# A change to a kernel

A Trainium2 kernel in raw Bass. Each change is traced through the code before it is run; then its result is given, and at the end why.

## The inputs

From the reference program:

~~~python
D_MODEL = 1024
BATCH = 1
SEQ = 256
DEPTH = 2
D_FF = 2816
RET_HEADS = 4
RET_QK_DIM = 128
RET_V_DIM = 128
RET_CHUNK = 128
MLA_HEADS = 8
MLA_NOPE = 64
MLA_ROPE = 32
MLA_V = 64
Q_LORA = 256
KV_LORA = 128
Q_BLOCK = 128
ROPE_THETA = 10000.0
EPS = 1e-6
RET_Q_W = RET_HEADS * RET_QK_DIM
RET_V_W = RET_HEADS * RET_V_DIM
IN_SPLITS = [RET_Q_W, RET_Q_W, RET_V_W, RET_V_W, Q_LORA, KV_LORA, MLA_ROPE]
IN_WIDTH = sum(IN_SPLITS)
IN_OFFSETS = list(np.cumsum(IN_SPLITS)[:-1])
MIX_WIDTH = RET_HEADS * RET_V_DIM + MLA_HEADS * MLA_V
DEPTH_2 = 1
GRID_W = 64
ATTN_HEADS = 8
ATTN_KV_HEADS = 2
GQA_GROUP = ATTN_HEADS // ATTN_KV_HEADS
HEAD_DIM = 64
ROPE_AXIS_DIM = HEAD_DIM // 2
HGRN_HEADS = 4
HGRN_DK = 128
HGRN_DV = 128
HGRN_CHUNK = 32
HGRN_SCALE = HGRN_DK ** -0.5
N_GROUPS = 4
EXPERTS_PER_GROUP = 8
N_EXPERTS = N_GROUPS * EXPERTS_PER_GROUP
TOP_K = 2
D_EXPERT = 512
ATTN_Q_W = ATTN_HEADS * HEAD_DIM
ATTN_KV_W = ATTN_KV_HEADS * HEAD_DIM
HGRN_K_W = HGRN_HEADS * HGRN_DK
def setup_inputs(seed=0):
    out = dict(first_inputs(seed))
    for name, value in second_inputs(seed + 1).items():
        if name != "x":
            out[name + "_2"] = value
    return out
def setup_inputs(seed=0):
    import zlib
    import numpy as np
    out = dict(_drawn_inputs(seed))
    spreads = {}
    factors = {'ret_head_norm': 3.318,
     'q_lat_norm': 7.483,
     'kv_lat_norm': 6.282,
     'qn_nope': 5.081,
     'qn_rope': 8.0,
     'kn_nope': 8.0,
     'kn_rope': 8.0,
     'g_mix_2': 3.902,
     'q_norm_2': 8.0,
     'k_norm_2': 8.0,
     'hgrn_norm_2': 18.97,
     'lb_fwd_2': 3.49,
     'lb_bwd_2': 3.903,
     'b_router_group_2': 30.456,
     'b_router_expert_2': 64.0,
     'g_ffn_2': 8.0,
     'w_router_group_2': 3.465,
     'w_router_expert_2': 3.402,
     'w_exp_gate_2': 3.228,
     'w_exp_up_2': 3.019,
     'w_exp_down_2': 3.013}
    for name, (base, spread) in spreads.items():
        noise = np.random.default_rng([zlib.crc32(name.encode()), seed]).standard_normal(out[name].shape)
        drawn = base * np.exp(spread * noise) if base else spread * noise
        out[name] = __import__('jax').numpy.asarray(drawn.astype(out[name].dtype))
    for name, factor in factors.items():
        out[name] = (out[name] * factor).astype(out[name].dtype)
    return out
~~~

## The kernel

This version passes the check below. Parts that the changes do not touch are left out, as marked.

~~~python
import math
from contextlib import ExitStack
import numpy as np
import concourse.bass as bass
from concourse import mybir
ACT = mybir.ActivationFunctionType
ALU = mybir.AluOpType
F32 = mybir.dt.float32
F32R = mybir.dt.float32r
I32 = mybir.dt.int32
AX = mybir.AxisListType.X
P = 128
D = 1024
S = 256
T = S // P
KC = D // P
# ... lines 17 to 25 left out
RH, RD = 4, 128
MH, NOPE, ROPE = 8, 64, 32
QD = NOPE + ROPE
LAT = 384
NF = RD // 2 + ROPE // 2
MLA_SCALE = QD ** -0.5
AH, AKV, AD = 8, 2, 64
GH, GD, GC = 4, 128, 32
# ... lines 34 to 44 left out
def constants():
    lg = np.log(1.0 - 2.0 ** (-5.0 - np.arange(RH, dtype=np.float64)))
    m, c = np.arange(P)[:, None, None], np.arange(S)[None, None, :]
    rel = (c - m).astype(np.float64)
    decay = np.where(rel >= 0, np.exp(np.maximum(rel, 0) * lg[None, :, None]), 0.0) * RD ** -0.5
    keep = np.where(np.arange(P)[:, None] >= np.arange(P)[None, :], 0.0, -1e30)
    mask = np.concatenate([keep, np.zeros((P, P)), keep], axis=1)
    inv = [1.0 / (np.float32(10000.0) ** (np.arange(0, d, 2, dtype=np.float32) / np.float32(d))) for d in (RD, ROPE)]
    freq = np.broadcast_to(np.concatenate(inv).astype(np.float32), (P, NF))
    ids = [np.repeat(np.arange(S // 64), 64), np.tile(np.arange(64), S // 64)]
    fr = np.float32(10000.0) ** (-np.arange(0, AD // 2, 2, dtype=np.float32) / np.float32(AD // 2))
    angle = np.concatenate([i.astype(np.float32)[:, None] * fr for i in ids], axis=1)
    axial = np.stack([np.cos(angle), np.sin(angle)]).reshape(2, T, P, AD // 2).transpose(2, 0, 1, 3)
# ... lines 58 to 66 left out
    before = np.triu(np.ones((P, P)), 1)
# ... lines 68 to 73 left out
def program(nc, a, out, stages):
    with ExitStack() as ctx:
        def sb(name, shape, dt=F32):
            return ctx.enter_context(nc.sbuf_tensor(name, shape, dt))
        def sem(name):
            return ctx.enter_context(nc.semaphore(name))
        base = (nc.sbuf_base + 31) // 32 * 32
        KB = 1024
        def at(name, shape, kb, dt=F32):
            return nc.alloc_sbuf_tensor_at(name, shape, dt, offset=base + int(kb * KB))
        raw = at("raw", [P, 2, 3, 2 * HALF], 0)
        whi = at("whi", [P, SLOTS, HALF], 48, F32R)
        wlo = at("wlo", [P, SLOTS, HALF], 72, F32R)
        x = at("x", [P, T, D], 96)
        xn = at("xn", [P, T, D], 104)
        hhi = at("hhi", [P, KC, S], 112, F32R)
        hlo = at("hlo", [P, KC, S], 120, F32R)
        gain = at("gain", [P, D], 128)
        gr = at("gr", [P, 2, S], 128)
        rb = at("rb", [P, T, P], 130)
        rcol = at("rcol", [P, S], 206)
        gcols = at("gcols", [P, len(NORMS), KC], 207)
        nr = at("nr", [P, 3, T], 207.25)
        th = at("th", [P, 2, S], 132)
        sg = at("sg", [P, 2, S], 134)
        act_f = at("act_f", [P, 2, S], 136)
        act_hi = at("act_hi", [P, 2, S], 138, F32R)
        act_lo = at("act_lo", [P, 2, S], 140, F32R)
        y = at("y", [P, T, D], 142)
        qkT = at("qkT", [P, 2, RH, S], 150)
        rows = at("rows", [P, 2, T, RH * RD], 158)
        v = at("v", [P, T, RH * RD], 166)
        gg = at("gg", [P, T, RH * RD], 170)
        scT = at("scT", [P, RH, 3 * P], 174)
        lat_hi = at("lat_hi", [P, 3, S], 180, F32R)
        lat_lo = at("lat_lo", [P, 3, S], 183, F32R)
        q = at("q", [P, T, MH * QD], 186)
        kvs = at("kvs", [P, T, MH * P], 132)
        b4 = at("b4", [P, T, CB], 104)
        latn = at("latn", [P, T, LAT], 107.5)
        krn = at("krn", [P, T, ROPE], 110.5)
        krt = at("krt", [P, T, ROPE], 110.75)
        tmp = at("tmp", [P, T, RH * RD], 142)
        sq = at("sq", [P, T, 2 * LAT], 158)
        sqq = at("sqq", [P, T, MH * QD], 104)
        sqk = at("sqk", [P, T, MH * NOPE], 120)
        kf = at("kf", [P, T, MH * QD], 174)
        qrt = at("qrt", [P, T, MH * ROPE], 124)
# ... lines 122 to 136 left out
        g_v = at("g_v", [P, T, GH * GD], 172)
        g_ksr = [at(f"g_ksr{d}", [P, T, GH * GD], 176 + 4 * d) for d in range(2)]
        g_aT = [at(f"g_aT{d}", [P, T, GH * P], 184 + 4 * d) for d in range(2)]
        NST = 3
        state = at("state", [P, NST, GH * GD], 104)
        reach = at("reach", [P, 2, P], 110, I32)
        g_64 = at("g_64", [P, 2, AD], 128)
        aqkv = at("aqkv", [P, T, 768], 192.5)
        axial = at("axial", [P, 2, T, AD // 2], 198.5)
        g_hn = at("g_hn", [P, GD], 199)
        g_g = at("g_g", [P, T, GH * GD], 199.5)
# ... lines 148 to 153 left out
        aT_q = at("aT_q", [P, AH, S], 148)
        aT_k = at("aT_k", [P, AKV, S], 156)
# ... lines 156 to 158 left out
        yy = at("yy", [P, T, D], 104)
        gate = [at(f"gate{c}", [P, T, 512], 132 + 4 * c) for c in range(4)]
        merged = at("merged", [P, T, D], 176)
        h_sq = at("h_sq", [P, T, 512], 184)
        ident = at("ident", [P, P], 192)
        decay = at("decay", [P, RH, S], 192.5)
        causal = at("causal", [P, 3 * P], 196.5)
        cos_r = at("cos_r", [P, T, RD // 2], 198)
        sin_r = at("sin_r", [P, T, RD // 2], 198.5)
        cos_m = at("cos_m", [P, T, ROPE // 2], 199)
        sin_m = at("sin_m", [P, T, ROPE // 2], 199.125)
        g_ret = at("g_ret", [P, RH * RD], 199.25)
# ... lines 171 to 173 left out
        small = at("small", [P, 6, 64], 203.5)
        expert_gu = [at(f"expert_gu{e}", [P, KC, Q, 2 * P], kb) for e, kb in enumerate((0, 48, 142))]
        expert_dn = [at(f"expert_dn{e}", [P, FK, D], kb + 32) for e, kb in enumerate((0, 48, 142))]
# ... lines 177 to 186 left out
        cum = at("cum", [P, NE + 1], 124.25, I32)
        one = at("one", [P, T, 12], 124.5)
        diag = at("diag", [P, 8, P], 126)
        y_sb = at("y_sb", [P, D // Q], 136)
# ... lines 191 to 205 left out
        pos_i = at("pos_i", [P, T], 205, I32)
        ang = at("ang", [P, T, NF], 142)
        turns = at("turns", [P, T, NF], 143)
        freq = at("freq", [P, NF], 144)
        sums = at("sums", [P, 2, MH, T], 205.25)
        bank = [ctx.enter_context(nc.psum_tensor(f"bank{i}", [P, 512], F32)) for i in range(8)]
        Y = bank[0:4]
        GU = bank[4:6]
        TR = [bank[6], bank[7], bank[4], bank[5]]
        raw_landed = [[sem(f"raw_landed{p}{j}") for j in range(3)] for p in range(2)]
        hi_ready = sem("hi_ready")
        lo_ready = sem("lo_ready")
        split_used = sem("split_used")
        x_loaded = sem("x_loaded")
        consts_loaded = sem("consts_loaded")
# ... lines 221 to 226 stand in the diff
        gr_ready = sem("gr_ready")
        hq_ready = sem("hq_ready")
        x_ready = sem("x_ready")
        squares_ready = sem("squares_ready")
        xn_ready = sem("xn_ready")
        tr_ready = sem("tr_ready")
        hhi_ready = sem("hhi_ready")
        hlo_ready = sem("hlo_ready")
        th_ready = sem("th_ready")
        sg_ready = sem("sg_ready")
        actf_ready = sem("actf_ready")
        acthi_ready = sem("acthi_ready")
        actlo_ready = sem("actlo_ready")
# ... lines 240 to 272 left out
        aqk_ready = sem("aqk_ready")
# ... lines 274 to 355 left out
        plan = []
        b0, m0 = 0, SLOTS - 1
        moe = stages[-1][0] == "moe"
        for st in stages[:-1] if moe else stages:
            nb = {"ffn": BATCH_FFN, "mid": BATCH_MID, "mix2": BATCH_MIX2}[st[0]]
            plan.append((st, b0, m0))
            b0, m0 = b0 + nb, m0 + 6 * nb
        def batches(i):
            return {"ffn": BATCH_FFN, "mid": BATCH_MID, "mix2": BATCH_MIX2}[plan[i][0][0]]
        def halves(d):
            return [(0, GC // 2), (GC // 2, GC)][::-1 if d else 1]
        def layer(st):
            return 0 if st[0] in ("mix2", "moe") else st[1]
        def kind_index(i):
            return sum(plan[k][0][0] == plan[i][0][0] for k in range(i))
        def turned(i, j=0):
            done = sum({"ffn": KC, "mid": KC + 4, "mix2": KC + 8}[plan[k][0][0]] for k in range(i))
# ... lines 373 to 419 left out
        def last_use(i, k):
            st, b, m = plan[i]
            if st[0] != "ffn":
# ... lines 423 to 426 left out
        def landed_view(par, st, job, half):
            r = raw[:, par, job % 3, :]
            if st[0] == "ffn":
# ... lines 430 to 434 left out
        MID_HALF = [n for _, n in mid_jobs(0)]
        MIX2_HALF = [n for _, n in mix2_jobs()] if "w_in_2" in a else None
# ... lines 437 to 445 left out
        def _(sp):
# ... lines 447 to 454 left out
            def ffn_batch(i, par, cols, wait):
                _, l, n = plan[i][0]
                wg, wu, wd = (a[f"ffn{n}_w_{w}"] for w in ("gate", "up", "down"))
                for j in range(3):
# ... lines 459 to 463 left out
                    else:
                        src = wd[l, bass.ds(cols * 2 * P, 2 * P), :].rearrange("(h p) n -> p h n", p=P)
                        dst = raw[:, par, j, :].rearrange("p (h n) -> p h n", n=D)
# ... lines 467 to 477 left out
            for i, (st, b, m) in enumerate(plan):
                before = [None if i == 0 else last_use(i - 1, batches(i - 1) - 2 + k) for k in range(2)]
                if st[0] == "ffn":
# ... lines 481 to 502 left out
            if moe:
# ... lines 504 to 509 left out
                sp.wait_ge(tr_ready, turned(last, 2) + 4)
                expert(2, 2, None)
                sp.wait_ge(x_ready, 4 * last + 4)
                expert(1, 1, None)
                sp.wait_ge(cum_ready, 1)
                with sp.Fori(0, NE // RING - 1) as r:
                    for j in range(RING):
                        expert(r * RING + (RING + j), j, sp.value_load(cum[0:1, bass.ds(r * RING + (j + 1), 1)],
                                                                       min_val=1, max_val=MAXB))
                for e in range(NE // RING * RING, NE):
                    expert(e, e % RING, sp.value_load(cum[0:1, e - RING + 1:e - RING + 2], min_val=1, max_val=MAXB))
            sp.wait_ge(x_ready, 4 * len(stages))
            sp.dma_start(out[0].rearrange("(t p) d -> p t d", p=P), x[:]).then_inc(stored, 16)
            sp.wait_ge(stored, 16)
# ... lines 524 to 535 stand in the diff
                    for d in range(2):
                        nc.gpsimd.memset(g_aT[d][:], 0.0).then_inc(zero_ready, 1)
# ... lines 538 to 543 stand in the diff
                    last_mid = i
                    l = st[1]
                    for dst, src in [
                        (g_ret[:], a["ret_head_norm"][l:l + 1].rearrange("a h d -> a (h d)")),
                        (g_lat[:, 0:S], a["q_lat_norm"][l:l + 1, :]), (g_lat[:, S:LAT], a["kv_lat_norm"][l:l + 1, :]),
                        (g_q[:, 0:NOPE], a["qn_nope"][l:l + 1, :]), (g_q[:, NOPE:QD], a["qn_rope"][l:l + 1, :]),
# ... lines 550 to 559 stand in the diff
                    (b_router[:, 0:NG], a["b_router_group_2"][0:1, :].broadcast_to([P, NG])),
                    (b_router[:, NG:], a["b_router_expert_2"][0:1, :].broadcast_to([P, NE])),
# ... lines 562 to 567 stand in the diff
                act.wait_ge(raw_landed[par][job % 3], value)
                if not (isinstance(m, int) and m < SLOTS):
                    act.wait_ge(split_used, OPEN + m - (SLOTS - 1))
                src = landed_view(par, st, job, half)
                nc.scalar.activation(slot_view(whi, slot, src), src, ACT.Copy).then_inc(hi_ready, inc)
            def norm_columns(i):
                if i == 0:
                    act.wait_ge(gcols_loaded, 16)
                for k in range(KC):
                    act.wait_ge(tr_ready, turned(i) + k // 2 * 2 + 2)
                    nc.scalar.activation(hhi[:, k, :], bank[4 + k // 2][:, (k % 2) * S:(k % 2 + 1) * S], ACT.Identity,
                                         scale=gcols[:, i, k:k + 1]).then_inc(hhi_ready, 1)
            def norm_square(i, t):
                act.wait_ge(x_ready, 4 * i + 2 * t - 2) if i else act.wait_ge(x_loaded, 32)
                nc.scalar.activation(xn[:, t, :], x[:, t, :], ACT.Square,
                                     accum_out=small[:, 0, t:t + 1]).then_inc(squares_ready, 1)
# ... lines 584 to 597 left out
            def ffn(i):
# ... lines 599 to 632 left out
            def mixer(i):
# ... lines 634 to 639 left out
                for t in range(T):
                    nc.scalar.activation(b4[:, t, :], bank[t][:, 0:CB], ACT.Identity, scale=nr[:, 0, t:t + 1]).then_inc(b4_ready, 1)
                for t in range(T):
                    nc.scalar.activation(sq[:, t, 0:CB], bank[t][:, 0:CB], ACT.Square, scale=nr[:, 0, t:t + 1]).then_inc(b4sq_ready, 1)
# ... lines 644 to 651 left out
                for t in range(T):
                    nc.scalar.activation(v[:, t, :], bank[2 + t][:], ACT.Identity, scale=nr[:, 0, t:t + 1]).then_inc(v_ready, 1)
                splits(17)
                act.wait_ge(split_used, OPEN + mid_pos(i, 9, 1) + 1)
                for t in range(T):
                    nc.scalar.activation(gg[:, t, :], bank[t][:], ACT.Tanh, scale=nr[:, 2, t:t + 1]).then_inc(gth_ready, 1)
# ... lines 658 to 681 left out
                for t in range(T):
                    nc.scalar.activation(sqk[:, t, :].rearrange("p (h c) -> p h c", c=NOPE),
                                         kvs[:, t, :].rearrange("p (h c) -> p h c", c=P)[:, :, 0:NOPE],
# ... lines 685 to 693 left out
                for h in range(MH):
                    for t in range(T):
                        w = slice(0, P) if t == 0 else slice(P, 3 * P)
                        nc.scalar.activation(prob[:, h, w], prob[:, h, w], ACT.Exp, scale=MLA_SCALE,
                                             bias=small[:, 2, 2 * h + t:2 * h + t + 1],
# ... lines 699 to 701 left out
            def mixer2(i):
# ... lines 703 to 706 left out
                def decays(d):
                    act.wait_ge(gr_ready, 22 * kinds("ffn") + 4 * d + 4)
# ... lines 709 to 722 left out
                def gates(c):
                    product(15 + 2 * c)
                    for t in range(T):
                        nc.scalar.activation(gate[c][:, t, :], bank[6 + t][:], ACT.Tanh, scale=nr[:, 2, t:t + 1]).then_inc(gate_th_ready, 1)
# ... lines 727 to 748 left out
                for t in range(T):
                    nc.scalar.activation(g_v[:, t, :], bank[4 + t][:], ACT.Identity, scale=nr[:, 0, t:t + 1]).then_inc(v2_ready, 1)
                splits(21)
                product(9)
                for t in range(T):
                    nc.scalar.activation(aqkv[:, t, 0:512], bank[6 + t][:], ACT.Identity, scale=nr[:, 0, t:t + 1]).then_inc(aq2_ready, 1)
# ... lines 755 to 758 left out
                for t in range(T):
                    nc.scalar.activation(aqkv[:, t, 512:768], bank[4 + t][:, 0:S], ACT.Identity, scale=nr[:, 0, t:t + 1]).then_inc(aq2_ready, 1)
# ... lines 761 to 763 left out
                for t in range(T):
                    nc.scalar.activation(g_g[:, t, :], bank[6 + t][:], ACT.Tanh, scale=nr[:, 2, t:t + 1]).then_inc(hgth_ready, 1)
# ... lines 766 to 780 left out
                for g in range(6):
# ... lines 782 to 784 left out
                    dst = aT_q[0:AD, 4 * e:4 * e + 4, t * P:(t + 1) * P] if e < 2 else aT_k[0:AD, :, t * P:(t + 1) * P]
                    nc.scalar.activation(dst, bank[2 + g % 4][0:AD, 0:n * P].rearrange("p (h c) -> p h c", c=P),
# ... lines 787 to 789 left out
                for G in range(AKV):
# ... lines 791 to 793 left out
                    for h in range(4):
                        for t in range(T):
                            c = 8 * G + 2 * h + t
                            nc.scalar.activation(a_pr[:, h, t, :], bank[2 + h][:, t * S:(t + 1) * S], ACT.Exp, scale=AD ** -0.5,
                                                 bias=small[:, 2, c:c + 1],
# ... lines 799 to 803 left out
            def experts(i):
# ... lines 805 to 820 left out
                with act.Fori(0, total) as k:
# ... lines 822 to 824 left out
                    nc.scalar.activation(y_sb[:], bank[5][:, 0:D // Q], ACT.Copy).then_inc(y_copied, 1)
            def sines():
# ... lines 827 to 829 left out
                for (s_, n0, n1) in ((sin_r, 0, RD // 2), (sin_m, RD // 2, NF)):
# ... lines 831 to 833 left out
            for i, (st, b, m) in enumerate(plan):
                if i:
                    norm_square(i, 0)
                norm_columns(i)
                if i == 0:
                    first_splits(0)
                    norm_square(i, 0)
                norm_square(i, 1)
                if i == 0:
                    sines()
                {"ffn": ffn, "mid": mixer, "mix2": mixer2}[st[0]](i)
            if moe:
                for t in range(T):
                    norm_square(len(plan), t)
                experts(len(plan))
# ... lines 849 to 854 stand in the diff
                    step.then_inc(dve_step, 1)
                dve.wait_ge(dve_step, steps[0])
            def split_lo(st, par, job, half, m, slot, inc=1):
                dve.wait_ge(hi_ready, m + 1)
                src = landed_view(par, st, job, half)
                nc.vector.tensor_tensor(slot_view(wlo, slot, src), src,
                                        slot_view(whi, slot, src).bitcast(F32), ALU.subtract).then_inc(lo_ready, inc)
            def first_splits(i):
# ... lines 863 to 876 stand in the diff
                if i == 0:
                    dve.wait_ge(gcols_loaded, 16)
                for k in range(KC):
                    dve.wait_ge(hhi_ready, turned(i) + k // 2 * 2 + 2)
                    nc.vector.scalar_tensor_tensor(hlo[:, k, :], bank[4 + k // 2][:, (k % 2) * S:(k % 2 + 1) * S],
                                                   gcols[:, i, k:k + 1], hhi[:, k, :].bitcast(F32),
# ... lines 883 to 890 stand in the diff
                    for t in range(T):
                        nc.vector.tensor_copy(rb[:, t, :], nr[:, 0, t:t + 1].broadcast_to([P, P])).then_inc(rb_ready, 1)
            def columns(n):
                for g in range(4):
                    t, h = g // 2, g % 2
                    dve.wait_ge(hhi_ready, n + g + 1)
                    nc.vector.tensor_tensor(hlo[:, 4 * h:4 * h + 4, t * P:(t + 1) * P],
                                            TR[g][:].rearrange("p (k c) -> p k c", c=P),
                                            hhi[:, 4 * h:4 * h + 4, t * P:(t + 1) * P].bitcast(F32),
                                            ALU.subtract).then_inc(hlo_ready, 1)
            def update_x(i, scale):
                for t in range(T):
                    dve.wait_ge(y_ready, T * i + t + 1)
                    for h in range(2):
                        by = nr[:, scale, t:t + 1] if isinstance(scale, int) else scale
# ... lines 906 to 908 left out
            def ffn(i):
# ... lines 910 to 951 left out
            def sum_squares(c0, src, n):
                return nc.vector.tensor_reduce(small[:, 0, c0:c0 + n], src, AX, ALU.add)
            def mixer(i):
# ... lines 955 to 957 left out
                def rope(t, o, src, ready):
                    c = cos_r[:, t:t + 1, :].broadcast_to([P, 2 * RH, RD // 2])
                    s_ = sin_r[:, t:t + 1, :].broadcast_to([P, 2 * RH, RD // 2])
                    xx = src.rearrange("p (g d) -> p g d", d=RD // 2)
                    r = rows[:, o, t, :]
                    by = nr[:, 0, t:t + 1]
                    link(nc.vector.scalar_tensor_tensor(r.rearrange("p (g d) -> p g d", d=RD // 2), xx, by, c, ALU.mult, ALU.mult),
                         nc.vector.scalar_tensor_tensor(tmp[:, t, :].rearrange("p (g d) -> p g d", d=RD // 2), xx, by, s_,
                                                        ALU.mult, ALU.mult))
                    r = r.rearrange("p (h s d) -> p h s d", s=2, d=RD // 2)
                    w = tmp[:, t, :].rearrange("p (h s d) -> p h s d", s=2, d=RD // 2)
                    nc.vector.tensor_tensor(r[:, :, 0, :], r[:, :, 0, :], w[:, :, 1, :], ALU.subtract)
                    nc.vector.tensor_tensor(r[:, :, 1, :], r[:, :, 1, :], w[:, :, 0, :], ALU.add).then_inc(ready, 1)
                splits(5)
# ... lines 972 to 980 stand in the diff
                    for o, (c0, c1) in enumerate([(0, S), (S, LAT)]):
                        nc.vector.scalar_tensor_tensor(latn[:, t, c0:c1], b4[:, t, c0:c1],
                                                       r[:, 2 * o + t:2 * o + t + 1], g_lat[:, c0:c1],
                                                       ALU.mult, ALU.mult).then_inc(latn_ready, 1)
                link(*[nc.vector.scalar_tensor_tensor(krn[:, t, :], b4[:, t, LAT:CB], r[:, 4 + t:5 + t],
                                                      g_k[:, NOPE:QD], ALU.mult, ALU.mult) for t in range(T)])
                hr = ROPE // 2
                link(*[nc.vector.tensor_tensor(krt[:, :, k * hr:(k + 1) * hr], krn[:, :, k * hr:(k + 1) * hr], sin_m[:], ALU.mult)
                       for k in range(2)])
                link(*[nc.vector.tensor_tensor(krn[:, :, k * hr:(k + 1) * hr], krn[:, :, k * hr:(k + 1) * hr], cos_m[:], ALU.mult)
                       for k in range(2)])
                link(nc.vector.tensor_tensor(krn[:, :, 0:hr], krn[:, :, 0:hr], krt[:, :, hr:ROPE], ALU.subtract),
                     nc.vector.tensor_tensor(krn[:, :, hr:ROPE], krn[:, :, hr:ROPE], krt[:, :, 0:hr], ALU.add))
# ... lines 994 to 1012 left out
                for t in range(T):
                    nc.vector.scalar_tensor_tensor(gg[:, t, :], gg[:, t, :], nr[:, 2, t:t + 1], g_ret[:],
                                                   ALU.mult, ALU.mult).then_inc(gg_ready, 1)
                splits(21)
                for h in range(RH):
                    dve.wait_ge(rsc_ready, RH * z + h + 1)
                    nc.vector.tensor_tensor(scT[:, h, 0:S], bank[4 + h][:, 0:S], decay[:, h, :], ALU.mult)
                    nc.vector.tensor_tensor(scT[:, h, S:3 * P], bank[4 + h][:, S:3 * P], decay[:, h, 0:P],
                                            ALU.mult).then_inc(scT_ready, 1)
                splits(23)
                qv = q[:].rearrange("p t (h d) -> p (t h) d", d=QD)
                kv_ = kf[:].rearrange("p t (h d) -> p (t h) d", d=QD)
                kn = kvs[:].rearrange("p t (h d) -> p (t h) d", d=P)[:, :, 0:NOPE]
                sqv = sqq[:].rearrange("p t (h d) -> p (t h) d", d=QD)
                def spread(c0, n):
                    return r[:, c0:c0 + 16].rearrange("p (g o) -> p g o", o=1).broadcast_to([P, 16, n])
                def over_heads(g, n):
# ... lines 1030 to 1037 stand in the diff
                for t in range(T):
                    qr_ = q[:, t, :].rearrange("p (h d) -> p h d", d=QD)[:, :, NOPE:QD]
                    w = qrt[:, t, :].rearrange("p (h d) -> p h d", d=ROPE)
                    c = cos_m[:, t:t + 1, :].broadcast_to([P, MH, hr])
                    s_ = sin_m[:, t:t + 1, :].broadcast_to([P, MH, hr])
                    link(*[nc.vector.tensor_tensor(w[:, :, k * hr:(k + 1) * hr], qr_[:, :, k * hr:(k + 1) * hr], s_, ALU.mult)
                           for k in range(2)])
                    link(*[nc.vector.tensor_tensor(qr_[:, :, k * hr:(k + 1) * hr], qr_[:, :, k * hr:(k + 1) * hr], c, ALU.mult)
                           for k in range(2)])
                    nc.vector.tensor_tensor(qr_[:, :, 0:hr], qr_[:, :, 0:hr], w[:, :, hr:ROPE], ALU.subtract)
                    nc.vector.tensor_tensor(qr_[:, :, hr:ROPE], qr_[:, :, hr:ROPE], w[:, :, 0:hr], ALU.add).then_inc(qf_ready, 1)
# ... lines 1049 to 1056 stand in the diff
                        c = slice(h * RD, (h + 1) * RD)
                        nc.vector.scalar_tensor_tensor(y[:, t, c], bank[4 + t][:, c], r[:, RH * t + h:RH * t + h + 1],
                                                       gg[:, t, c], ALU.mult, ALU.mult).then_inc(yret_ready, 1)
# ... lines 1060 to 1067 stand in the diff
                    nc.vector.tensor_copy(kf[:, t, :].rearrange("p (h d) -> p h d", d=QD)[:, :, NOPE:QD],
                                          krn[:, t:t + 1, :].broadcast_to([P, MH, ROPE])).then_inc(kf_ready, 1)
                splits(29)
                for h in range(MH):
                    dve.wait_ge(msc_ready, MH * z + h + 1)
                    nc.vector.tensor_tensor(prob[:, h, :], bank[h][:, 0:3 * P], causal[:], ALU.add).then_inc(masked_ready, 1)
                dve.wait_ge(masked_ready, MH * (z + 1))
                mx = small[:, 5, 0:16].rearrange("p (h t) -> p h t", t=T)
                link(nc.vector.tensor_reduce(mx[:, :, 0], prob[:, :, 0:P], AX, ALU.max),
                     nc.vector.tensor_reduce(mx[:, :, 1], prob[:, :, P:3 * P], AX, ALU.max))
                nc.vector.tensor_scalar(small[:, 2, 0:16], small[:, 5, 0:16], -MLA_SCALE, None, ALU.mult).then_inc(negmax_ready, 1)
                for g in range(6):
                    dve.wait_ge(ptr_ready, 6 * z + g + 1)
# ... lines 1081 to 1084 left out
                for t in range(T):
                    nc.vector.tensor_tensor(y[:, t, 512:D].rearrange("p (h d) -> p h d", d=NOPE),
                                            bank[6 + t][:].rearrange("p (h d) -> p h d", d=NOPE),
                                            sums[:, 1, :, t:t + 1].broadcast_to([P, MH, NOPE]), ALU.mult).then_inc(ymla_ready, 1)
# ... lines 1089 to 1091 left out
            def mixer2(i):
                st, b, m = plan[i]
                splits = splitter(i)
                r = small[:, 3, :]
# ... lines 1096 to 1141 left out
                def states(d):
                    dve.wait_ge(dec2_ready, d + 1)
                    for s_ in range(NCH - 1):
# ... lines 1145 to 1152 left out
                        for h in range(GH):
                            c = slice(h * GD, (h + 1) * GD)
# ... lines 1155 to 1182 left out
                for h in range(GH):
                    nc.vector.scalar_tensor_tensor(g_q2[:, h, :], g_hq[:, h, :], GD ** -0.5, g_q2[:, h, :],
# ... lines 1185 to 1196 left out
                for t in range(T):
                    nc.vector.scalar_tensor_tensor(g_g[:, t, :].rearrange("p (h d) -> p h d", d=GD),
                                                   g_g[:, t, :].rearrange("p (h d) -> p h d", d=GD), nr[:, 2, t:t + 1],
                                                   g_hn[:].rearrange("p (o d) -> p o d", o=1).broadcast_to([P, GH, GD]),
                                                   ALU.mult, ALU.mult).then_inc(gg2_ready, 1)
                dve.wait_ge(zero_ready, 2)
                mask_scores(0)
                weigh(1)
                splits(33)
                states(0)
                mask_scores(1)
                splits(37)
                states(1)
                nh = AH + AKV
# ... lines 1211 to 1218 stand in the diff
                link(*[nc.vector.tensor_tensor(heads(aqkv, t), heads(aqkv, t), r[:, nh * t:nh * (t + 1)].rearrange(
                    "p (h o) -> p h o", o=1).broadcast_to([P, nh, AD]), ALU.mult) for t in range(T)])
                link(*[nc.vector.tensor_tensor(heads(aqkv, t)[:, h0:h1, :], heads(aqkv, t)[:, h0:h1, :],
                                               g_64[:, e:e + 1, :].broadcast_to([P, h1 - h0, AD]), ALU.mult)
                       for t in range(T) for e, (h0, h1) in enumerate([(0, AH), (AH, nh)])])
                def pair(w, t, e):
                    return heads(w, t).rearrange("p h (d s) -> p h d s", s=2)[:, :, :, e]
                for o, dst in ((1, a_w), (0, aqkv)):
                    link(*[nc.vector.tensor_tensor(pair(dst, t, e), pair(aqkv, t, e),
                                                   axial[:, o, t:t + 1, :].broadcast_to([P, nh, AD // 2]), ALU.mult)
                           for t in range(T) for e in range(2)])
                for t in range(T):
                    nc.vector.tensor_tensor(pair(aqkv, t, 0), pair(aqkv, t, 0), pair(a_w, t, 1), ALU.subtract)
                    nc.vector.tensor_tensor(pair(aqkv, t, 1), pair(aqkv, t, 1), pair(a_w, t, 0), ALU.add).then_inc(aqk_ready, 1)
                splits(41)
# ... lines 1234 to 1241 stand in the diff
                        c = slice(h * GD, (h + 1) * GD)
                        nc.vector.scalar_tensor_tensor(yy[:, t, 512 + h * GD:512 + (h + 1) * GD], bank[t][:, c],
                                                       r[:, GH * t + h:GH * t + h + 1], g_g[:, t, c],
                                                       ALU.mult, ALU.mult).then_inc(yh_ready, 1)
                dve.wait_ge(yh_ready, 8)
                splits(45)
                for G in range(AKV):
                    c = slice(8 * G, 8 * G + 8)
                    tops = []
                    for h in range(4):
                        dve.wait_ge(as_ready, 4 * G + h + 1)
                        link(nc.vector.tensor_reduce(small[:, 5, 8 * G + 2 * h:8 * G + 2 * h + 2],
                                                     bank[2 + h][:].rearrange("p (t c) -> p t c", c=S), AX, ALU.max))
                    nc.vector.tensor_scalar(small[:, 2, c], small[:, 5, c], -(AD ** -0.5), None, ALU.mult).then_inc(amax_ready, 1)
# ... lines 1256 to 1264 left out
                for t in range(T):
                    nc.vector.tensor_tensor(yy[:, t, 0:512].rearrange("p (h d) -> p h d", d=AD),
                                            bank[t][:].rearrange("p (h d) -> p h d", d=AD),
                                            sums[:, 1, :, t:t + 1].broadcast_to([P, AH, AD]), ALU.mult).then_inc(ya_ready, 1)
# ... lines 1269 to 1272 left out
                    link(*[nc.vector.scalar_tensor_tensor(merged[:, t, c * 512:(c + 1) * 512], gate[c][:, t, :], 1.0,
                                                          bank[2 * c + t][:], ALU.add, ALU.mult) for t in range(T)])
                splits(53)
                for c in range(2):
                    product(24 + c)
                    link(*[nc.vector.scalar_tensor_tensor(h_sq[:, t, :], gate[2 + c][:, t, :], 1.0,
                                                          bank[4 + 2 * c + t][:], ALU.add, ALU.mult) for t in range(T)])
                    for t in range(T):
                        w = merged[:, t, c * 512:(c + 1) * 512]
                        nc.vector.tensor_tensor(w, w, h_sq[:, t, :], ALU.add).then_inc(merged_ready, 1)
                    dve.wait_ge(merged_ready, 2 * c + 2)
                columns(turned(i, 2))
                splits(59)
# ... lines 1286 to 1294 stand in the diff
                                                   ALU.mult, ALU.mult).then_inc(xn_ready, 1)
            def experts(i):
                low = route[:, 0:NE]
                c = NE
                first_slot = route[:, c:c + MAXB + 1]
                c += MAXB + 1
                slot_of = route[:, c:c + MAXB + 1]
                c += MAXB + 1
                limits = route[:, c:c + S // BS - 1]
                c += S // BS - 1
                iota = route[:, c:c + NE]
                V = nc.vector
                def value(j, t=slice(0, T)):
# ... lines 1308 to 1368 left out
                link(*[V.scalar_tensor_tensor(e8[:, t, :], blocks[:, 0, :], float(BS), bank[5][:, t * NE:(t + 1) * NE],
# ... lines 1370 to 1384 left out
                def slots_to_columns(value_):
                    dve.wait_ge(gathered, value_)
                    V.transpose(h_e[:].rearrange("p k s -> p (k s)"), bank[6][:, 0:D // Q]).then_inc(he_ready, 1)
# ... lines 1388 to 1407 left out
            def angles():
                dve.wait_ge(consts_loaded, 64)
                pf = small[:, 0, 0:T]
# ... lines 1411 to 1420 left out
                link(nc.vector.tensor_scalar(cos_r[:], turns[:, :, 0:RD // 2], -2.0, 1.0, ALU.mult, ALU.add),
                     nc.vector.tensor_scalar(cos_m[:], turns[:, :, RD // 2:NF], -2.0, 1.0, ALU.mult, ALU.add))
            for i, (st, b, m) in enumerate(plan):
# ... lines 1424 to 1429 left out
                {"ffn": ffn, "mid": mixer, "mix2": mixer2}[st[0]](i)
            if moe:
# ... lines 1432 to 1436 left out
        def _(pe):
# ... lines 1438 to 1466 left out
            def ffn(i):
# ... lines 1468 to 1507 left out
            def mixer(i):
# ... lines 1509 to 1562 left out
                for g in range(4):
                    o, t = g // 2, g % 2
                    for h in range(RH):
# ... lines 1566 to 1579 left out
                for h in range(RH):
# ... lines 1581 to 1593 left out
                pe.wait_ge(scT_ready, RH * (z + 1))
                for t in range(T):
                    for h in range(RH):
                        o = bank[4 + t][:, h * RD:(h + 1) * RD]
                        vh = slice(h * RD, (h + 1) * RD)
# ... lines 1599 to 1628 left out
                for t in range(T):
                    for h in range(MH):
                        o = bank[6 + t][:, h * NOPE:(h + 1) * NOPE]
                        c = slice(h * P + NOPE, (h + 1) * P)
# ... lines 1633 to 1639 left out
            def mixer2(i):
# ... lines 1641 to 1661 left out
                def linear_columns(jobs, banks):
                    for e, (job, half) in enumerate(halves_of(jobs)):
                        wh, wl = split_parts(job, half, 512)
                        for kk in range(2):
# ... lines 1666 to 1668 left out
                            for h in range(GH):
                                c = slice(h * GD, (h + 1) * GD)
# ... lines 1671 to 1700 left out
                def across(d):
                    for s_ in range(NCH):
# ... lines 1703 to 1706 left out
                        if s_ < NCH - 1:
                            if k >= 2:
                                pe.wait_ge(state_ready, k - 1)
                            for h in range(GH):
                                c = slice(h * GD, (h + 1) * GD)
                                ins = nc.tensor.matmul(bank[4 + k % 2][:, c], g_ksr[d][pj, t, c], g_v[pj, t, c], start=True, stop=True)
                            ins.then_inc(kvp_ready, 1)
                        if s_:
                            pe.wait_ge(state_ready, k)
                            for h in range(GH):
                                c = slice(h * GD, (h + 1) * GD)
# ... lines 1718 to 1747 left out
                for g in range(6):
                    t, e = divmod(g, 3)
                    pe.wait_ge(aqk_ready, 2)
                    if g >= 4:
                        pe.wait_ge(aT_ready, g - 3)
                    for h in range(4 if e < 2 else 2):
                        ins = nc.tensor.transpose(bank[2 + g % 4][0:AD, h * P:(h + 1) * P],
                                                  aqkv[:, t, (4 * e + h) * AD:(4 * e + h + 1) * AD], ident[:])
                    ins.then_inc(atr_ready, 1)
                gates(3)
                for G in range(AKV):
# ... lines 1759 to 1761 left out
                    for h in range(4):
                        for t in range(T):
                            ins = nc.tensor.matmul(bank[2 + h][:, t * S:(t + 1) * S], aT_q[0:AD, 4 * G + h, t * P:(t + 1) * P],
                                                   aT_k[0:AD, G, :], start=True, stop=True)
# ... lines 1766 to 1774 left out
                    for t in range(T):
                        for h in range(4):
                            for k in range(2):
                                ins = nc.tensor.matmul(bank[t][:, (4 * G + h) * AD:(4 * G + h + 1) * AD], a_pT[:, 4 * h + 2 * t + k, :],
                                                       aqkv[:, k, 640 + G * AD:640 + (G + 1) * AD], start=k == 0, stop=k == 1)
# ... lines 1780 to 1803 left out
            def experts(i):
# ... lines 1805 to 1841 left out
                def gather():
                    for t in range(T):
                        for q_ in range(Q):
                            ins = nc.tensor.matmul(bank[6][BS * q_:BS * (q_ + 1), 0:D // Q], take[:, t, :],
                                                   xn[:, t, q_ * (D // Q):(q_ + 1) * (D // Q)], start=t == 0, stop=t == 1,
# ... lines 1847 to 1851 left out
                def block_of(k, j, landed):
# ... lines 1853 to 1868 left out
                    for c in range(FK):
                        for q_ in range(Q):
                            ins = nc.tensor.matmul(bank[5][BS * q_:BS * (q_ + 1), 0:D // Q], e_hidT[:, c, :],
                                                   expert_dn[j][:, c, q_ * (D // Q):(q_ + 1) * (D // Q)],
# ... lines 1873 to 1893 left out
            for i, (st, b, m) in enumerate(plan):
                norm_columns(i)
                {"ffn": ffn, "mid": mixer, "mix2": mixer2}[st[0]](i)
            if moe:
                experts(len(plan))
STAGES = [st for l in range(DEPTH) for st in (("ffn", l, 1), ("mid", l), ("ffn", l, 2))] + [("mix2",), ("moe",)]
def kernel(**inputs):
# ... lines 1901 to 1906 left out
    arrays["lb_cols"] = np.ascontiguousarray(bounds.reshape(2, 2, GH, GD).transpose(3, 0, 1, 2))
# ... lines 1908 to 1910 left out
    arrays["exp_dn"] = np.ascontiguousarray(down.reshape(NE, Q, FK, BS, D).transpose(0, 1, 3, 2, 4).reshape(NE, P, FK * D))
# ... lines 1912 to 1918 left out
    out = nc.dram_tensor("out", (1, S, D), F32, kind="ExternalOutput").ap()
# ... lines 1920 to 1922 left out
~~~

## The check

Each version is built for the chip and then run in the instruction-level simulator with its race detector on. The run must end, and the outputs must be finite and agree with the reference within bounds. A version can fail by a data race, a semaphore race, a deadlock, NaN or inf, wrong values, a read of memory that it has not written, or a refusal by the build. The simulator fills memory that was never written with NaN and refuses most reads of bytes that still belong to an earlier tile.

## Change 1, to the kernel above

~~~diff
--- before.py
+++ after.py
@@ -221,6 +221,8 @@
         gain_loaded = sem("gain_loaded")
         gcols_loaded = sem("gcols_loaded")
         nr_ready = sem("nr_ready")
+        mean_ready = sem("mean_ready")
+        root_ready = sem("root_ready")
         rb_ready = sem("rb_ready")
         rcol_made = sem("rcol_made")
         rcol_ready = sem("rcol_ready")
@@ -524,12 +526,18 @@
         @block.gpsimd
         def _(gp):
             last_mid = None
+            means = [0]
+            def rsqrt(w, y=small[:, 3, :]):
+                means[0] += 1
+                gp.wait_ge(mean_ready, means[0])
+                nc.gpsimd.tensor_scalar(y[:, 0:w], small[:, 1, 0:w], -0.5, None, ALU.pow).then_inc(root_ready, 1)
             for i, (st, b, m) in enumerate(plan):
                 if st[0] == "mix2":
                     gp.wait_ge(x_ready, 4 * i)
                     for dst, src in [(axial[:], a["axial"]), (lb_in[:], a["lb_cols"]),
                                      (g_hn[:], a["hgrn_norm_2"][0:1, :].broadcast_to([P, GD]))]:
                         gp.dma_start(dst, src).then_inc(m2_loaded, 16)
+                    rsqrt(T, nr[:, 0, :])
                     gp.wait_ge(rcol_ready, rcol_index(i) + 1)
                     for dst, src in [(carry[:], a["carry"]), (reach[:], a["reach"])]:
                         gp.dma_start(dst, src).then_inc(late_loaded, 16)
@@ -538,6 +546,13 @@
                     gp.wait_ge(t2_ready, 4)
                     for e, src in enumerate((a["q_norm_2"], a["k_norm_2"])):
                         gp.dma_start(g_64[:, e, :], src[0:1, :].broadcast_to([P, AD])).then_inc(late_loaded, 16)
+                    rsqrt(T * (AH + AKV))
+                    if moe:
+                        gp.wait_ge(aqk_ready, 2)
+                        gp.dma_start(gain[:], a["g_ffn_2"][0:1, :].broadcast_to([P, D])).then_inc(gain_loaded, 16)
+                    rsqrt(T * GH)
+                if st[0] == "ffn":
+                    rsqrt(T, nr[:, 0, :])
                 if st[0] == "mid":
                     if last_mid is not None:
                         gp.wait_ge(x_ready, 4 * last_mid + 4)
@@ -550,10 +565,12 @@
                         (g_k[:, 0:NOPE], a["kn_nope"][l:l + 1, :]), (g_k[:, NOPE:QD], a["kn_rope"][l:l + 1, :]),
                     ]:
                         gp.dma_start(dst, src.broadcast_to([P, dst.shape[1]])).then_inc(mgain_loaded, 16)
+                    rsqrt(T, nr[:, 0, :])
+                    rsqrt(6)
+                    rsqrt(32)
+                    rsqrt(T * RH)
+                    rsqrt(16)
             if moe:
-                i = len(plan)
-                gp.wait_ge(aqk_ready, 2)
-                gp.dma_start(gain[:], a["g_ffn_2"][0:1, :].broadcast_to([P, D])).then_inc(gain_loaded, 16)
                 gp.wait_ge(ya_ready, 2)
                 for dst, src in [
                     (w_router[:], a["router"]),
@@ -562,6 +579,7 @@
                     (route[:], a["route"]), (square[:], a["square"]),
                 ]:
                     gp.dma_start(dst, src).then_inc(route_loaded, 16)
+                rsqrt(T)
         @block.scalar
         def _(act):
             def split_hi(st, par, value, job, half, m, slot, inc=1):
@@ -849,6 +867,7 @@
         @block.vector
         def _(dve):
             steps = [0]
+            roots = [0]
             def link(*ins):
                 for step in ins:
                     steps[0] += 1
@@ -863,14 +882,10 @@
                 st, b, m = plan[i]
                 for o, (job, half) in enumerate([(0, 0), (1, 0), (0, 1), (1, 1)]):
                     split_lo(st, b % 2, job, half, first4(m)[o], first4(m)[o], 2 if o == 1 else 1)
-            def rsqrt(w, y):
-                h, o = small[:, 1, 0:w], small[:, 4, 0:w]
-                link(nc.vector.tensor_scalar(o.bitcast(I32), h.bitcast(I32), 1, None, ALU.logical_shift_right))
-                link(nc.vector.tensor_scalar(y.bitcast(I32), o.bitcast(I32), -1.0, float(0x5f3759df), ALU.mult, ALU.add))
-                for _ in range(3):
-                    link(nc.vector.tensor_tensor(o, y, y, ALU.mult))
-                    link(nc.vector.scalar_tensor_tensor(o, o, -0.5, h, ALU.mult, ALU.mult))
-                    link(nc.vector.scalar_tensor_tensor(y, o, 1.5, y, ALU.add, ALU.mult))
+            def rsqrt(means):
+                means[-1].then_inc(mean_ready, 1)
+                roots[0] += 1
+                dve.wait_ge(root_ready, roots[0])
             def mean_eps(c0, c1, n):
                 return nc.vector.tensor_scalar(small[:, 1, c0:c1], small[:, 0, c0:c1], 1.0 / n, EPS, ALU.mult, ALU.add)
             def norm_columns(i):
@@ -883,8 +898,7 @@
                                                    ALU.mult, ALU.subtract).then_inc(hlo_ready, 1)
             def norm_scale(i):
                 dve.wait_ge(squares_ready, 2 * i + 2)
-                link(mean_eps(0, T, D))
-                rsqrt(T, nr[:, 0, :])
+                rsqrt([mean_eps(0, T, D)])
                 nc.vector.tensor_scalar(nr[:, 1, :], nr[:, 0, :], 0.25, None, ALU.mult)
                 nc.vector.tensor_scalar(nr[:, 2, :], nr[:, 0, :], 0.5, None, ALU.mult).then_inc(nr_ready, 1)
                 if plan[i][0][0] != "mid":
@@ -972,9 +986,8 @@
                 dve.wait_ge(b4sq_ready, 2 * z + 2)
                 link(sum_squares(0, sq[:, :, 0:S], 2),
                      sum_squares(2, sq[:, :, S:LAT], 2), sum_squares(4, sq[:, :, LAT:CB], 2))
-                link(mean_eps(0, 2, S), mean_eps(2, 4, P), mean_eps(4, 6, ROPE))
+                rsqrt([mean_eps(0, 2, S), mean_eps(2, 4, P), mean_eps(4, 6, ROPE)])
                 r = small[:, 3, :]
-                rsqrt(6, r[:, 0:6])
                 dve.wait_ge(mgain_loaded, 112 * (z + 1))
                 dve.wait_ge(b4_ready, 2 * z + 2)
                 for t in range(T):
@@ -1030,8 +1043,7 @@
                     return g.rearrange("p (o d) -> p o d", o=1).broadcast_to([P, 16, n])
                 dve.wait_ge(qsq_ready, 2 * z + 2)
                 link(sum_squares(0, sqv[:, :, 0:NOPE], 16), sum_squares(16, sqv[:, :, NOPE:QD], 16))
-                link(mean_eps(0, 16, NOPE), mean_eps(16, 32, ROPE))
-                rsqrt(32, r[:, 0:32])
+                rsqrt([mean_eps(0, 16, NOPE), mean_eps(16, 32, ROPE)])
                 link(nc.vector.tensor_tensor(qv[:, :, 0:NOPE], qv[:, :, 0:NOPE], spread(0, NOPE), ALU.mult),
                      nc.vector.tensor_tensor(qv[:, :, NOPE:QD], qv[:, :, NOPE:QD], spread(16, ROPE), ALU.mult))
                 link(nc.vector.tensor_tensor(qv, qv, over_heads(g_q[:], QD), ALU.mult))
@@ -1049,8 +1061,7 @@
                 for t in range(T):
                     dve.wait_ge(yrsq_ready, 2 * z + t + 1)
                     link(sum_squares(RH * t, sq[:, t, 0:512].rearrange("p (h d) -> p h d", d=RD), RH))
-                link(mean_eps(0, T * RH, RD))
-                rsqrt(T * RH, r[:, 0:T * RH])
+                rsqrt([mean_eps(0, T * RH, RD)])
                 dve.wait_ge(gg_ready, 2 * z + 2)
                 for t in range(T):
                     for h in range(RH):
@@ -1060,8 +1071,7 @@
                 dve.wait_ge(yret_ready, 8 * z + 8)
                 dve.wait_ge(ksq_ready, 2 * z + 2)
                 link(sum_squares(0, sqk[:].rearrange("p t (h d) -> p (t h) d", d=NOPE), 16))
-                link(mean_eps(0, 16, NOPE))
-                rsqrt(16, r[:, 0:16])
+                rsqrt([mean_eps(0, 16, NOPE)])
                 link(nc.vector.tensor_tensor(kv_[:, :, 0:NOPE], kn, spread(0, NOPE), ALU.mult))
                 link(nc.vector.tensor_tensor(kv_[:, :, 0:NOPE], kv_[:, :, 0:NOPE], over_heads(g_k[:, 0:NOPE], NOPE), ALU.mult))
                 for t in range(T):
@@ -1211,8 +1221,7 @@
                 dve.wait_ge(asq_ready, 2)
                 dve.wait_ge(late_loaded, 64)
                 link(sum_squares(0, a_sq[:].rearrange("p t (h d) -> p (t h) d", d=AD), T * nh))
-                link(mean_eps(0, T * nh, AD))
-                rsqrt(T * nh, r[:, 0:T * nh])
+                rsqrt([mean_eps(0, T * nh, AD)])
                 def heads(w, t):
                     return w[:, t, 0:640].rearrange("p (h d) -> p h d", d=AD)
                 dve.wait_ge(aq2_ready, 4)
@@ -1234,8 +1243,7 @@
                 for t in range(T):
                     dve.wait_ge(osq_ready, t + 1)
                     link(sum_squares(GH * t, h_sq[:, t, :].rearrange("p (h d) -> p h d", d=GD), GH))
-                link(mean_eps(0, T * GH, GD))
-                rsqrt(T * GH, r[:, 0:T * GH])
+                rsqrt([mean_eps(0, T * GH, GD)])
                 dve.wait_ge(gg2_ready, 2)
                 for t in range(T):
                     for h in range(GH):
@@ -1286,9 +1294,8 @@
                 update_x(i, 0.5)
             def norm_rows(i):
                 dve.wait_ge(squares_ready, 2 * i + 2)
-                link(mean_eps(0, T, D))
+                rsqrt([mean_eps(0, T, D)])
                 r = small[:, 3, 0:T]
-                rsqrt(T, r)
                 dve.wait_ge(gain_loaded, 16)
                 for t in range(T):
                     nc.vector.scalar_tensor_tensor(xn[:, t, :], x[:, t, :], r[:, t:t + 1], gain[:],
~~~

### Trace

1. The hunks, in order.
- Two semaphores are added: `mean_ready` and `root_ready`.
- The gpsimd block gets `rsqrt(w, y)`: wait on `mean_ready`, `tensor_scalar` with `pow` -0.5 from `small[:, 1, 0:w]` into `small[:, 3]` or `nr[:, 0, :]`, then `root_ready` +1.
- Its mix2 branch gets three calls, and the `gain` load moves in between them. A one-call ffn branch is added.
- Its mid branch gets five calls, widths 2, 6, 32, 8, 16. Its moe tail loses the gain load and gets `rsqrt(T)`.
- The vector block gets `roots`. Its `rsqrt` now increments `mean_ready` on the last mean and waits on `root_ready`.
- Eight call sites change: `norm_scale`, four in `mixer`, two in `mixer2`, and `norm_rows`.

2. Do both sides call in the same order with the same widths?
- ffn: VectorE calls through `norm_scale` (T=2), GpSimd `rsqrt(T, nr[:, 0, :])`.
- mid: VectorE runs `norm_scale`, then means 0:6, 0:32, 0:T*RH=8, 0:16. GpSimd runs T, 6, 32, 8, 16.
- mix2: VectorE runs 2, T*nh=20, T*GH=8. GpSimd runs T, T*(8+2)=20, 8.
- moe: VectorE runs `norm_rows`, GpSimd `rsqrt(T)` into `small[:, 3]`, where `r = small[:, 3, 0:T]` reads.

For the six ffn and mid stages the counts are 1, 5, 1, 1, 5, 1 = 14, then 3 for mix2 and 1 for moe, 18 in all. The first GpSimd wait is 1, the first mid uses 2..6, the second mid 9..13, mix2 15..17, moe 18. VectorE's `roots` takes the same values. The driver lines that call `norm_scale` are left out. Its `!= "mid"` test and `squares_ready, 2 * i + 2` fit one call per stage. The counts match.

3. Is every mean visible when only `means[-1]` increments? In mid the first two, `mean_eps(0, 2, S)` and `mean_eps(2, 4, P)`, carry no increment, and the third carries +1. The Trainium skill calls the VectorE queue strict FIFO and says an engine-attached update fires at completion. Instructions on that queue finish in order, so the last increment follows the earlier writes. `rope` likewise publishes two half-row writes through one `then_inc(ready, 1)`. Their inputs in `small[:, 0]` come from linked sums, each waited for through `dve_step`, or from ScalarE behind `squares_ready`. Visibility holds.

4. Can GpSimd overwrite a root still being read? `small[:, 3]` is read by VectorE as `r`. For example `latn`, `krn` and the q scaling read it in mid. The next overwrite waits on a `mean_ready` increment issued behind those reads on the same queue. Between widths 6 and 32 the `krn` ops are also linked, and before width 16 there is `dve.wait_ge(yret_ready, 8 * z + 8)`. For `nr[:, 0, :]`, ScalarE of the previous stage reads it as a scale. VectorE waits `squares_ready, 2 * i + 2` before the mean, and those squares come after the earlier ScalarE work. GpSimd inherits that order through `mean_ready`. Both overwrites are ordered.

5. Can VectorE overwrite `small[:, 1]` during the GpSimd read? Each call ends in `dve.wait_ge(root_ready, roots[0])`, and the increment comes from the reading instruction itself. ScalarE reads `nr[:, 0]` behind `nr_ready`, incremented by VectorE after that wait, and `rb` is copied after it too. The old `link` tail is gone, yet `steps[0]` counts only instructions that increment `dve_step`, so `dve_step` targets stay reachable. Row 4 of `small` loses its writer; the printed lines show no other reader.

6. Can a wait be met by different increments? `mean_ready` rises only on VectorE, and call n+1 cannot increment before root n is back. `root_ready` rises only on GpSimd. Each wait has exactly one increment that can meet it.

7. Does GpSimd now block something needed by the mean it waits for? ffn: nothing else sits there. mid: the seven `mgain_loaded` DMAs precede all five roots. VectorE waits `mgain_loaded, 112 * (z + 1)` after the second root, so at z=1 the target 224 is issued before root 9. The wait `x_ready, 4 * last_mid + 4` in front belongs to an already finished stage. These loads now issue later than before, which only adds order.

8. mix2, same question.
- `x_ready, 4 * i` is met by the previous stage, and the three `m2_loaded` DMAs go out before root 15. Then `rcol_ready` is awaited, and it needs `nr` from that root, already issued.
- `carry` and `reach` follow, then the two memsets for `zero_ready`. VectorE's `zero_ready, 2` comes before its second root, and so do the memsets.
- `t2_ready, 4`, whose producer is left out, was awaited here before; no root on this queue lies between it and root 15. The `g_64` loads bring `late_loaded` to 64, which VectorE awaits before mean 16, and root 16 is behind them.
- `aqk_ready, 2` comes from VectorE after root 16, before mean 17. No cycle forms.

9. Does the moved gain load touch live bytes? `gain` covers 128..132 KiB, and `g_64` sits at 128. Its last reads precede the `aqk_ready` increments on VectorE, and the load still waits for 2 of them. mix2 is the last entry of `plan`, so the old wait is kept with the same value. The load is neither earlier nor less guarded.

10. moe: `ya_ready, 2`, the route loads, then root 18. VectorE's mean 18 needs `squares_ready` after the last x update, which itself follows `ya_ready`. `norm_rows` then waits `gain_loaded, 16`, issued before root 17. The removed `i = len(plan)` has no use left in the gpsimd block.

11. Is the new operand legal and equal in value? Input and output are SBUF F32 with at most 32 elements, so GpSimd's lack of a PSUM port does not matter. The slice `small[:, 3, :][:, 0:w]` has 64 columns to cut from. The Trainium skill does not say which ALU operations GpSimd accepts, so `pow` there is the open point. The value (mean+EPS)^-0.5 is positive-based and replaces an approximation of the same quantity, so no NaN arises and accuracy does not fall by intent. `nr[:, 1]` and `nr[:, 2]` are still scaled from it by 0.25 and 0.5.

12. Weighing: the counts, orderings and moved load all close. The riskiest new access is the GpSimd write of `nr[:, 0, :]` over ScalarE's old reads, closed by `dve.wait_ge(squares_ready, 2 * i + 2)` together with `gp.wait_ge(mean_ready, means[0])`. The residual risk is a build refusal of `pow` on GpSimd. The forecast is that the version passes.

Verdict before the run: it passes the check (chance of passing: 84 in 100).

### Result

The version was refused by the build.

~~~text
AssertionError: tensor_scalar on nc.gpsimd: op0=pow and op1=bypass must each be one of bypass, add, subtract, mult, max, min, is_equal, is_gt, is_ge, is_le, is_lt, the Pool engine's TENSOR_SCALAR op set (neuron-cc: NCC_IXCG966 "Instruction engine check failed (Pool)"; a bit-vector op pair is a Vector-engine-only form there, NCC_IBIR766). not_equal and the bit-vector ops run on nc.vector.tensor_scalar; divide, pow, mod and abs_max on neither engine's tensor_scalar
  line 1927, in kernel: program(nc, aps, out, STAGES)
  line 526, in program: @block.gpsimd
  line 555, in _: rsqrt(T, nr[:, 0, :])
  line 533, in rsqrt: nc.gpsimd.tensor_scalar(y[:, 0:w], small[:, 1, 0:w], -0.5, None, ALU.pow).then_inc(root_ready, 1)
~~~

## Trying a fix

Step 11 left `pow` on GpSimd open, and the build closes it: `op0=pow` is outside the Pool op set, first at `rsqrt(T, nr[:, 0, :])`. The root must be formed there from `mult` and `add`; VectorE's `tensor_scalar` lacks `pow` too. All calls share this one instruction.

~~~diff
--- before.py
+++ after.py
@@ -528,8 +528,19 @@
             last_mid = None
             means = [0]
+            root_steps = [0]
+            def root_step(ins):
+                root_steps[0] += 1
+                ins.then_inc(root_ready, 1)
+                gp.wait_ge(root_ready, root_steps[0])
             def rsqrt(w, y=small[:, 3, :]):
+                h, o, y = small[:, 1, 0:w], small[:, 4, 0:w], y[:, 0:w]
                 means[0] += 1
                 gp.wait_ge(mean_ready, means[0])
-                nc.gpsimd.tensor_scalar(y[:, 0:w], small[:, 1, 0:w], -0.5, None, ALU.pow).then_inc(root_ready, 1)
+                root_step(nc.gpsimd.tensor_scalar(y.bitcast(I32), h.bitcast(I32), -0.5, float(0x5f3759df), ALU.mult, ALU.add))
+                for _ in range(3):
+                    root_step(nc.gpsimd.tensor_tensor(o, y, y, ALU.mult))
+                    root_step(nc.gpsimd.tensor_tensor(o, o, h, ALU.mult))
+                    root_step(nc.gpsimd.tensor_scalar(o, o, -0.5, 1.5, ALU.mult, ALU.add))
+                    root_step(nc.gpsimd.tensor_tensor(y, y, o, ALU.mult))
             for i, (st, b, m) in enumerate(plan):
                 if st[0] == "mix2":
@@ -885,5 +896,5 @@
             def rsqrt(means):
                 means[-1].then_inc(mean_ready, 1)
-                roots[0] += 1
+                roots[0] += 13
                 dve.wait_ge(root_ready, roots[0])
             def mean_eps(c0, c1, n):
~~~

Every GpSimd operation is now `mult` or `add`. One seed and three rounds of four steps give 13 increments, matching VectorE's target, and 18 calls reach 234. Each step waits for the one before, and row 4 of `small` is scratch as before. The halved integer seed is rounded in fp32, which three Newton rounds absorb. The main risks are a Pool rule on int32 operands with float immediates, or a fault the refusal hid. Chance of passing: 80 in 100.

The patched version passed the check.

The run confirms that the patched version builds and passes, with its outputs within the bounds; the check does not compare the roots themselves, and the version was not run on a chip. The patch cures the fault and keeps the roots on GpSimd. It gives up the single instruction: thirteen now form a root. "Every GpSimd operation" is too wide, as two `memset` calls on `g_aT` remain. "must be formed" is too strong, as the message speaks of `tensor_scalar` alone.

## Why change 1 failed

The operation set that the engine accepts for this instruction decides the case. It comes from the build's message. Before the change, VectorE's `rsqrt` kept to a logical shift, `mult` and `add`, all accepted there. The semaphores, the counts and the moved `gain` load play no part.

On a chip. The build refuses this version, so no program exists and nothing reaches a chip.

The trace in hindsight. Step 11 checked memory, dtype and width, and left the operation itself as "the open point". Step 12 named a build refusal as "the residual risk" and still forecast a pass. That took for granted what no printed line showed.

The printed code invited doubt, without proving the rule. The old `rsqrt` used a shift, an integer constant and three rounds of `mult` and `add`, and no `pow` stands in the printed lines before the change.

Step 3 rests on the order of the queue and on the increment firing at completion, not on the drain: the Trainium skill's page on VectorE says that the drain is not a data-visibility fence and warns about same-engine reads after writes. The patched version keeps those lines and passes, so the run does not fault its conclusion. The counts 1, 5, 1, 1, 5, 1, then 3 and 1, total 18, recount correctly.

To carry over. When a change moves arithmetic to another engine or puts a new ALU operation into an instruction, check that operation against the set that this engine accepts for this exact instruction form.
